# A change to a kernel

A Trainium2 kernel in Tile. Each change is traced through the code before it is run; then its result is given, and at the end why.

## The reference

~~~python
import math
import jax, jax.numpy as jnp
from jax import lax
import numpy as np
D_MODEL = 1024
BATCH = 1
SEQ = 512
DEPTH = 2
DEC_BATCH = 8
DEC_SEQ = 4
PAST_LEN = 4096
PAGE_SIZE = 128
N_RET_HEADS = 4
HD_QK = 128
HD_V = 256
D_RET_QK = N_RET_HEADS * HD_QK
D_RET_V = N_RET_HEADS * HD_V
D_CONV = 1024
CONV_W = 3
D_FF = 2816
CHUNK = 128
ROPE_BASE = 10000.0
NORM_EPS = 1e-6
N_NORMS = 6
IN_SIZES = (D_RET_QK, D_RET_QK, D_RET_V, D_RET_V, D_CONV, D_CONV, D_CONV, 2 * D_MODEL)
N_IN = sum(IN_SIZES)
kernel_name = "retention_shortconv_gated_hybrid_step"
def rmsnorm(x, g):
    xf = x.astype(jnp.float32)
    y = xf * lax.rsqrt(jnp.mean(xf * xf, axis=-1, keepdims=True) + NORM_EPS)
    return (y * g.astype(jnp.float32)).astype(x.dtype)
def head_rmsnorm(x):
    xf = x.astype(jnp.float32)
    return (xf * lax.rsqrt(jnp.mean(xf * xf, axis=-1, keepdims=True) + NORM_EPS)).astype(x.dtype)
def swiglu(x, w_up, w_down):
    gate, up = jnp.split(x @ w_up, 2, axis=-1)
    return (jax.nn.silu(gate) * up) @ w_down
def rotary(x, pos):
    d = x.shape[-1]
    half = d // 2
    inv_freq = ROPE_BASE ** (-(jnp.arange(half, dtype=jnp.float32) * 2.0 / d))
    ang = pos.astype(jnp.float32)[:, None] * inv_freq[None, :]
    cos = jnp.cos(ang)[None, :, None, :]
    sin = jnp.sin(ang)[None, :, None, :]
    xf = x.astype(jnp.float32)
    x1, x2 = xf[..., :half], xf[..., half:]
    return jnp.concatenate([x1 * cos - x2 * sin, x2 * cos + x1 * sin], axis=-1).astype(x.dtype)
def log_gammas():
    gam = 1.0 - jnp.exp(jnp.linspace(math.log(1.0 / 32), math.log(1.0 / 512), N_RET_HEADS, dtype=jnp.float32))
    return jnp.log(gam)
def retention(q, k, v, s0):
    B, T, H, _ = q.shape
    C = math.gcd(T, CHUNK)
    n = T // C
    lg = log_gammas()
    idx = jnp.arange(C, dtype=jnp.float32)
    diff = idx[:, None] - idx[None, :]
    dmat = jnp.where(diff[None] >= 0, jnp.exp(jnp.maximum(diff, 0.0)[None] * lg[:, None, None]), 0.0)
    xi = jnp.exp((idx[:, None] + 1.0) * lg[None, :])[None, :, :, None]
    zeta = jnp.exp((C - 1.0 - idx)[:, None] * lg[None, :])[None, :, :, None]
    g_chunk = jnp.exp(C * lg)[None, :, None, None]
    def to_chunks(t):
        return t.astype(jnp.float32).reshape(B, n, C, H, t.shape[-1]).transpose(1, 0, 2, 3, 4)
    def step(s, blk):
        qc, kc, vc = blk
        scores = jnp.einsum('bihd,bjhd->bhij', qc, kc) * dmat[None]
        inner = jnp.einsum('bhij,bjhe->bihe', scores, vc)
        cross = jnp.einsum('bihd,bhde->bihe', qc, s) * xi
        s_new = g_chunk * s + jnp.einsum('bjhd,bjhe->bhde', kc * zeta, vc)
        return s_new, inner + cross
    s_fin, o = lax.scan(step, s0.astype(jnp.float32), (to_chunks(q), to_chunks(k), to_chunks(v)))
    o = o.transpose(1, 0, 2, 3, 4).reshape(B, T, H, HD_V)
    return o.astype(v.dtype), s_fin.astype(s0.dtype)
def short_conv(a, buf, w):
    T = a.shape[1]
    full = jnp.concatenate([buf.astype(a.dtype), a], axis=1)
    z = sum(w[i] * full[:, i:i + T] for i in range(CONV_W))
    return z, full[:, -(CONV_W - 1):]
def mixer(u, pos, s0, buf0, w_in, conv_w, w_ret_out, w_conv_out, w_o):
    B, T, _ = u.shape
    proj = u @ w_in
    cuts = [int(c) for c in np.cumsum(IN_SIZES)[:-1]]
    q, k, v, g, bg, cg, xc, gates = jnp.split(proj, cuts, axis=-1)
    q = rotary(q.reshape(B, T, N_RET_HEADS, HD_QK), pos)
    k = rotary(k.reshape(B, T, N_RET_HEADS, HD_QK), pos) * (HD_QK ** -0.5)
    v = v.reshape(B, T, N_RET_HEADS, HD_V)
    o, s_new = retention(q, k, v, s0)
    o = head_rmsnorm(o).reshape(B, T, D_RET_V)
    o_ret = (jax.nn.silu(g) * o) @ w_ret_out
    z, buf_new = short_conv(cg * xc, buf0, conv_w)
    o_conv = (bg * z) @ w_conv_out
    gate_r, gate_c = jnp.split(jax.nn.sigmoid(gates), 2, axis=-1)
    merged = gate_r * o_ret + gate_c * o_conv
    return merged @ w_o, s_new, buf_new
def layer(x, pos, s0, buf0, norms, w_ffn1_up, w_ffn1_down, w_in, conv_w, w_ret_out, w_conv_out, w_o,
          w_ffn2_up, w_ffn2_down):
    h = x + 0.5 * rmsnorm(swiglu(rmsnorm(x, norms[0]), w_ffn1_up, w_ffn1_down), norms[1])
    m, s_new, buf_new = mixer(rmsnorm(h, norms[2]), pos, s0, buf0, w_in, conv_w, w_ret_out, w_conv_out, w_o)
    h = h + rmsnorm(m, norms[3])
    h = h + 0.5 * rmsnorm(swiglu(rmsnorm(h, norms[4]), w_ffn2_up, w_ffn2_down), norms[5])
    return h, s_new, buf_new
def setup_inputs(seed: int = 0) -> dict:
    key = jax.random.key(seed)
    ks = jax.random.split(key, 16)
    f32 = jnp.float32
    def nrm(k, shape, scale):
        return jax.random.normal(k, shape, f32) * scale
    return {
        "x_prompt": nrm(ks[0], (BATCH, SEQ, D_MODEL), 1.0),
        "x_sample": nrm(ks[1], (DEC_BATCH, DEC_SEQ, D_MODEL), 1.0),
        "state_ret": nrm(ks[2], (DEPTH, DEC_BATCH, N_RET_HEADS, HD_QK, HD_V), 1.0),
        "state_conv": nrm(ks[3], (DEPTH, DEC_BATCH, CONV_W - 1, D_CONV), 0.5),
        "norms": 1.0 + nrm(ks[4], (DEPTH, N_NORMS, D_MODEL), 0.05),
        "w_ffn1_up": nrm(ks[5], (DEPTH, D_MODEL, 2 * D_FF), D_MODEL ** -0.5),
        "w_ffn1_down": nrm(ks[6], (DEPTH, D_FF, D_MODEL), D_FF ** -0.5),
        "w_in": nrm(ks[7], (DEPTH, D_MODEL, N_IN), D_MODEL ** -0.5),
        "conv_w": nrm(ks[8], (DEPTH, CONV_W, D_CONV), CONV_W ** -0.5),
        "w_ret_out": nrm(ks[9], (DEPTH, D_RET_V, D_MODEL), D_RET_V ** -0.5),
        "w_conv_out": nrm(ks[10], (DEPTH, D_CONV, D_MODEL), D_CONV ** -0.5),
        "w_o": nrm(ks[11], (DEPTH, D_MODEL, D_MODEL), D_MODEL ** -0.5),
        "w_ffn2_up": nrm(ks[12], (DEPTH, D_MODEL, 2 * D_FF), D_MODEL ** -0.5),
        "w_ffn2_down": nrm(ks[13], (DEPTH, D_FF, D_MODEL), D_FF ** -0.5),
    }
def reference(x_prompt, x_sample, state_ret, state_conv, norms, w_ffn1_up, w_ffn1_down, w_in, conv_w,
              w_ret_out, w_conv_out, w_o, w_ffn2_up, w_ffn2_down):
    pos_p = jnp.arange(SEQ, dtype=jnp.int32)
    pos_s = PAST_LEN + jnp.arange(DEC_SEQ, dtype=jnp.int32)
    yp, ys = x_prompt, x_sample
    sp_list, bp_list, ss_list, bs_list = [], [], [], []
    for l in range(DEPTH):
        params = (norms[l], w_ffn1_up[l], w_ffn1_down[l], w_in[l], conv_w[l], w_ret_out[l], w_conv_out[l],
                  w_o[l], w_ffn2_up[l], w_ffn2_down[l])
        s0_p = jnp.zeros((BATCH, N_RET_HEADS, HD_QK, HD_V), x_prompt.dtype)
        b0_p = jnp.zeros((BATCH, CONV_W - 1, D_CONV), x_prompt.dtype)
        yp, sp, bp = layer(yp, pos_p, s0_p, b0_p, *params)
        ys, ss, bs = layer(ys, pos_s, state_ret[l], state_conv[l], *params)
        sp_list.append(sp); bp_list.append(bp); ss_list.append(ss); bs_list.append(bs)
    ret_state_prompt = jnp.stack(sp_list)
    conv_state_prompt = jnp.stack(bp_list)
    ret_state_sample = jnp.stack(ss_list)
    conv_state_sample = jnp.stack(bs_list)
    return (yp, ys, ret_state_prompt, conv_state_prompt, ret_state_sample, conv_state_sample)
_drawn_inputs = setup_inputs
def setup_inputs(seed=0):
    import zlib
    import numpy as np
    out = dict(_drawn_inputs(seed))
    spreads = {}
    factors = {}
    for name, (base, spread) in spreads.items():
        noise = np.random.default_rng([zlib.crc32(name.encode()), seed]).standard_normal(out[name].shape)
        drawn = base * np.exp(spread * noise) if base else spread * noise
        out[name] = __import__('jax').numpy.asarray(drawn.astype(out[name].dtype))
    for name, factor in factors.items():
        out[name] = (out[name] * factor).astype(out[name].dtype)
    return out
~~~

## The kernel

This version passes the check below. Parts that the changes do not touch are left out, as marked.

~~~python
import math
from contextlib import ExitStack
import numpy as np
import concourse.bass as bass
import concourse.tile as tile
from concourse import mybir
F32 = mybir.dt.float32
F32R = mybir.dt.float32r
AF = mybir.ActivationFunctionType
ALU = mybir.AluOpType
DM = 1024
SEQ = 512
DEPTH = 2
NB = 8
TS = 4
NS = NB * TS
NT = SEQ + NS
HALF = NT // 2
# ... lines 19 to 21 left out
DV = 256
DFF = 2816
P = 128
KT = DM // P
FT = DFF // P
PARTS = [(0, 8), (8, 15), (15, 22)]
# ... lines 28 to 42 stand in the diff
    return np.log(gam.astype(np.float64)).astype(np.float32)
def f32exp(x):
    return np.exp(x.astype(np.float32).astype(np.float64)).astype(np.float32)
def constant_table():
    c = np.zeros((P, C_END), np.float32)
    half = DQK // 2
# ... lines 49 to 52 left out
    c[:half, C_COS:C_COS + NT] = cos
    c[half:, C_COS:C_COS + NT] = cos
    c[:half, C_SIN:C_SIN + NT] = sin
    c[half:, C_SIN:C_SIN + NT] = -sin
    lg = log_gammas()
    idx = np.arange(P, dtype=np.float32)
    for h in range(NH):
        c[:, C_XI + h * P:C_XI + (h + 1) * P] = f32exp((idx + 1) * lg[h])[None, :]
        diff = idx[None, :] - idx[:, None]
        c[:, C_DM + h * P:C_DM + (h + 1) * P] = np.where(diff >= 0, f32exp(np.maximum(diff, 0) * lg[h]), 0)
        c[:, C_ZETA + h] = f32exp((P - 1 - idx) * lg[h])
        c[:, C_ZS + h * TS:C_ZS + (h + 1) * TS] = f32exp((TS - 1 - idx[:TS]) * lg[h])[None, :]
        row, col = np.arange(P) % NS, np.arange(NS)
        d = (col[None, :] % TS - row[:, None] % TS).astype(np.float32)
# ... lines 67 to 73 stand in the diff
    for b in range(NB):
        c[:, C_MB + b] = (np.arange(P) % NS) // TS == b
    c[:, C_NEG] = -((np.arange(P) // NS) % 2)
    return c
class Job:
    def __init__(self, w, mv, evac, before=None, after=None):
        self.w, self.mv, self.evac, self.before, self.after = w, mv, evac, before, after
class Trunk:
    def __init__(self, ctx, tc, a):
        self.tc, self.nc, self.a = tc, tc.nc, a
        self.cp = ctx.enter_context(tc.tile_pool(name="const", bufs=1))
        self.up = ctx.enter_context(tc.tile_pool(name="act", bufs=U_BUFS))
        self.tp = ctx.enter_context(tc.tile_pool(name="tmp", bufs=T_BUFS))
        self.wp = ctx.enter_context(tc.tile_pool(name="wts", bufs=1))
        self.pp = ctx.enter_context(tc.tile_pool(name="psum", bufs=1, space=bass.MemoryType.PSUM))
        self.uid = 0
        self.jobs = []
        self.n_loaded = self.n_prepped = 0
        self.raw, self.hl = {}, {}
        self.side = []
        self.clock = self.side_at = 0.0
    def name(self, s):
        self.uid += 1
        return f"{s}_{self.uid}"
    def u(self, s, dt=F32, shape=None):
        return self.up.tile(shape or [P, NT], dt, tag="u", name=self.name(s))
# ... lines 100 to 108 stand in the diff
        return slice(half * HALF, (half + 1) * HALF)
    def load(self, upto):
        while self.n_loaded < min(upto, len(self.jobs)):
            w = self.jobs[self.n_loaded].w
            n = w.shape[1]
            r = self.wp.tile([P, 1024], F32, tag="raw", bufs=RAW_BUFS, name=self.name("raw"))
# ... lines 115 to 121 stand in the diff
            r, n = self.raw.pop(i)
# ... lines 123 to 129 stand in the diff
    def mm(self, ps, w, x, start, stop):
        self.nc.tensor.matmul(out=ps[:, :HALF], lhsT=w, rhs=x, start=start, stop=stop)
    def step(self, i, k, nk, mv, banks):
        hi, lo = self.hl[i]
        ks = slice(k * P, (k + 1) * P)
        xh, xl = mv
        for half, ps in banks:
            self.mm(ps, hi[:, ks], xh[:, self.hs(half)], k == 0, False)
            self.mm(ps, hi[:, ks], xl[:, self.hs(half)], False, False)
        for half, ps in banks:
            self.mm(ps, lo[:, ks], xh[:, self.hs(half)], False, k == nk - 1)
        self.clock += 3 * len(banks) * 0.1157
    def run(self, i):
        j = self.jobs[i]
        self.prep(i + 1 + LOOK)
        if j.before:
            j.before()
        mv = j.mv()
        banks = [(0, self.ps()), (1, self.ps())]
        for k, m in enumerate(mv):
# ... lines 150 to 163 stand in the diff
            return
# ... lines 165 to 180 stand in the diff
        nc.scalar.activation(out=q, in_=y, func=AF.Square)
        nc.vector.scalar_tensor_tensor(out=q, in0=ps[:, :HALF], scalar=-0.5 / d, in1=q, op0=ALU.mult, op1=ALU.mult)
        nc.vector.scalar_tensor_tensor(out=out[:, self.hs(half)], in0=q, scalar=1.5, in1=y, op0=ALU.add, op1=ALU.mult)
    def split(self, hi, lo, x, sl):
        self.nc.scalar.activation(out=hi[:, sl], in_=x[:, sl], func=AF.Copy)
# ... lines 186 to 196 stand in the diff
        up, down = a["w_up"], a["w_down"]
        jobs = []
        ph["y"] = {}
        for pi, (p0, p1) in enumerate(PARTS):
            hh = {}
            def pair(i, hh=hh):
                st = {}
                def mv():
                    return list(zip(ph["xh"], ph["xl"]))
# ... lines 206 to 222 stand in the diff
            def dn(m, pi=pi, p0=p0, p1=p1, hh=hh):
                last = pi == len(PARTS) - 1
                def mv():
                    return [hh[i] for i in range(p0, p1)]
                def ev(half, ps):
                    s = self.hs(half)
                    if pi == 0:
                        if half == 0:
                            ph["y"][m] = self.u("y")
                        nc.scalar.activation(out=ph["y"][m][:, s], in_=ps[:, :HALF], func=AF.Copy)
                    else:
                        y = ph["y"][m][:, s]
                        nc.vector.tensor_tensor(out=y, in0=ps[:, :HALF], in1=y, op=ALU.add)
                        if last:
                            self.y_stats(ph, m, half)
                return Job(down[l, n, m, :, p0 * P:p1 * P], mv, ev)
            jobs += [dn(m) for m in range(KT)]
        return jobs
# ... lines 241 to 247 stand in the diff
        w = a["w_in"]
        jobs = []
        ret, rhl, bz, bzhl, rm, mhl = {}, {}, {}, {}, {}, {}
        ph["y"] = {}
        ph["ret"] = ret
        def mv():
            return list(zip(ph["xh"], ph["xl"]))
        def rot(half, ps, dst, s):
            sl = self.hs(half)
            t = self.t("rot")
            d = dst[:, sl]
            cr, sr = ph["cosr"], ph["sinr"]
            nc.vector.scalar_tensor_tensor(out=d, in0=ps[:, :HALF], scalar=s, in1=cr[:, sl], op0=ALU.mult, op1=ALU.mult)
            for o, i in ((slice(64, 128), slice(0, 64)), (slice(0, 64), slice(64, 128))):
                nc.vector.scalar_tensor_tensor(out=t[o, :], in0=ps[i, :HALF], scalar=s, in1=sr[i, sl],
                                               op0=ALU.mult, op1=ALU.mult)
            nc.vector.tensor_tensor(out=d, in0=d, in1=t, op=ALU.add)
        def head(h):
            st = {"h": h, "v": {}, "sg": {}}
            def ev_q(half, ps):
                if half == 0:
                    st["q"] = self.u("q")
                rot(half, ps, st["q"], 1.0)
            def ev_k(half, ps):
                if half == 0:
                    st["k"] = self.u("k")
                rot(half, ps, st["k"], QK_SCALE)
            def ev_v(e):
                def ev(half, ps):
                    if half == 0:
                        st["v"][e] = self.u("v")
# ... lines 279 to 296 left out
        def conv(f):
            st = {}
            def ev_cg(half, ps):
                t = st[half] = self.t("cg")
                nc.vector.tensor_tensor(out=t, in0=ps[:, :HALF], in1=ph["r2"][:, self.hs(half)], op=ALU.mult)
            def ev_xc(half, ps):
                if half == 0:
                    A = st["A"] = self.u("A")
                    S = st["S"] = self.tp.tile([P, NB, 6], F32, tag="as", bufs=2, name=self.name("as"))
                    nc.gpsimd.memset(A[:, 0:2], 0.0)
                    nc.gpsimd.tensor_copy(S[:, :, 0:2], ph["sc"][:, f])
                A, S = st["A"], st["S"]
# ... lines 309 to 312 left out
                if half == 1:
# ... lines 314 to 317 left out
                    cw = [self.cw[:, (l * 3 + i) * KT + f:(l * 3 + i) * KT + f + 1] for i in range(3)]
# ... lines 319 to 327 left out
            def ev_bg(half, ps):
                s = self.hs(half)
                t = self.t("bg")
                nc.vector.tensor_tensor(out=t, in0=ps[:, :HALF], in1=ph["r"][:, s], op=ALU.mult)
                nc.vector.tensor_tensor(out=st["z"][:, s], in0=st["z"][:, s], in1=t, op=ALU.mult)
                if half == 1:
                    bz[f] = st["z"]
                    if f >= 3:
                        split_bz(f)
            return [Job(w[l, I_CG + f], mv, ev_cg), Job(w[l, I_XC + f], mv, ev_xc), Job(w[l, I_BG + f], mv, ev_bg)]
        def split_bz(f):
            bzhl[f] = (self.u("bh", F32R), self.u("bl", F32R))
            self.split(*bzhl[f], bz.pop(f), slice(0, NT))
        def split_ret(f):
            rhl[f] = (self.u("rh", F32R), self.u("rl", F32R))
            self.split(*rhl[f], ret.pop(f), slice(0, NT))
        def out_pair(m, wi, wo, hl, last):
            st = {}
            def ev_gate(half, ps):
                if half == 0:
                    st["g"] = self.u("gate")
                s = self.hs(half)
                g = st["g"][:, s]
                nc.vector.tensor_tensor(out=g, in0=ps[:, :HALF], in1=ph["r"][:, s], op=ALU.mult)
                nc.scalar.activation(out=g, in_=g, func=AF.Sigmoid)
            def ev_out(half, ps):
                s = self.hs(half)
                g = st["g"][:, s]
                nc.vector.tensor_tensor(out=g, in0=ps[:, :HALF], in1=g, op=ALU.mult)
# ... lines 357 to 367 stand in the diff
                split_ret(f)
# ... lines 369 to 374 stand in the diff
                    ph["y"][m] = self.u("y")
                nc.scalar.activation(out=ph["y"][m][:, self.hs(half)], in_=ps[:, :HALF], func=AF.Copy)
                self.y_stats(ph, m, half)
            return Job(a["w_o"][l, m], lambda: [mhl[f] for f in range(KT)], ev)
        def out_states():
# ... lines 380 to 387 stand in the diff
        jobs[first].before = ready_ret
        first = len(jobs)
        for f in range(3, KT):
            jobs += conv(f)
        jobs[first].before = ready_conv
# ... lines 393 to 403 stand in the diff
    def mix_tables(self, ph, half):
        nc, s = self.nc, self.hs(half)
# ... lines 406 to 412 stand in the diff
        q, k, v, sg = st["q"], st["k"], st["v"], st["sg"]
        ident = self.c(C_ID, P)
        gam4 = float(self.g_sample[h])
        gamc = float(self.g_chunk[h])
        S = slice(SEQ, NT)
# ... lines 418 to 420 left out
        def every_b(at):
            return self.c(at, TS).unsqueeze(1).to_broadcast([P, NB, TS])
        kz, qx = self.tp.tile([P, NS], F32, tag="s", bufs=4, name=self.name("kz")), None
        nc.vector.tensor_tensor(out=bj(kz), in0=bj(k[:, S]), in1=every_b(C_ZS + h * TS), op=ALU.mult)
# ... lines 425 to 428 left out
        nc.vector.tensor_tensor(out=k4[:, :, 1], in0=kb, in1=k4[:, :, 0].bitcast(F32), op=ALU.subtract)
        for e in range(2):
# ... lines 431 to 433 left out
            nc.vector.tensor_tensor(out=v4[:, 1], in0=vb, in1=v4[:, 0].bitcast(F32), op=ALU.subtract)
        kr = self.u("kr")
        nc.vector.tensor_copy(kr[:, 0:128].rearrange("p (i t) -> p i t", i=4), k[:, S].unsqueeze(1).to_broadcast([P, 4, NS]))
        qx = self.tp.tile([P, NS], F32, tag="s", bufs=4, name=self.name("qx"))
        nc.vector.tensor_tensor(out=bj(qx), in0=bj(q[:, S]), in1=every_b(C_XI + h * P), op=ALU.mult)
        qm = self.qm.rearrange("p (b c) -> p b c", c=P + TS)
        nc.vector.tensor_copy(qm[:, :, 0:TS], bj(qx))
        nc.vector.tensor_tensor(out=qm[:, :, NS:NS + TS], in0=bj(qx), in1=qm[:, :, 0:TS].bitcast(F32), op=ALU.subtract)
# ... lines 442 to 444 left out
        def split_state(g):
            hi, lo = d["hl", g] = self.u("s0h", F32R, [P, 2, DV]), self.u("s0l", F32R, [P, 2, DV])
# ... lines 447 to 450 left out
        def s_transposes():
# ... lines 452 to 464 left out
        def s_scores():
# ... lines 466 to 476 left out
        def s_group(g):
            px, py = self.misc(), self.misc()
            hi, lo = d.pop(("hl", g))
            n = 0
            for b in range(2):
                lhsT = self.qm[:, (2 * g + b) * P:(2 * g + b + 1) * P]
                for x in (hi, lo):
                    nc.tensor.matmul(out=px[:, :DV], lhsT=lhsT, rhs=x[:, b], start=n == 0, stop=n == 3 and g != 0)
                    n += 1
            if g == 0:
                nc.tensor.matmul(out=px[:, :DV], lhsT=self.l1, rhs=d["v4"][:, :DV], start=False, stop=True)
            for b in range(2):
                nc.tensor.matmul(out=py[:, b * DV:(b + 1) * DV], lhsT=d["kb", g // 2][:, (2 * g + b) % 4],
                                 rhs=d["v4"][:, :DV], start=True, stop=True)
            self.clock += 0.7
            oc = d["oc"][:64, :DV]
            if g == 0:
                nc.scalar.activation(out=oc, in_=px[:64, :DV], func=AF.Copy)
            else:
                nc.vector.tensor_tensor(out=oc, in0=px[:64, :DV], in1=oc, op=ALU.add)
            s0 = d.pop(("s0", g))
            flat = s0.rearrange("p b e -> p (b e)")
            nc.vector.scalar_tensor_tensor(out=flat, in0=flat, scalar=gam4, in1=py, op0=ALU.mult, op1=ALU.add)
            nc.gpsimd.dma_start(out=a["ret_s"][l, 2 * g:2 * g + 2, h].rearrange("b d e -> d b e"), in_=s0)
            if g + 2 < 4:
                load_state(g + 2)
            if g + 1 < 4:
                split_state(g + 1)
            if g == 1:
                k_masks(1)
        def p_tk():
# ... lines 508 to 513 left out
        def p_tv(i):
            ps = self.misc()
            for c in range(2):
                for e in range(2):
                    at = (2 * i + c) * P
                    nc.tensor.transpose(ps[:, (2 * c + e) * P:(2 * c + e + 1) * P], v[e][:, at:at + P], ident)
            self.clock += 0.44
            d["vn", i] = self.u("vn")
            nc.scalar.activation(out=d["vn", i][:, :SEQ], in_=ps, func=AF.Copy)
        def p_scores():
# ... lines 524 to 536 left out
        def vn(c, e0, e1):
            at = (c % 2) * DV
# ... lines 539 to 541 left out
        def p_states(i):
            ps = self.misc()
            for c in (2 * i, 2 * i + 1):
                nc.tensor.matmul(out=ps[:, (c % 2) * DV:(c % 2 + 1) * DV], lhsT=d["kn"][:, c * P:(c + 1) * P],
                                 rhs=vn(c, 0, DV), start=True, stop=True)
            self.clock += 0.87
            d["S", i] = self.u("S")
            for c in (2 * i, 2 * i + 1):
                u = ps[:, (c % 2) * DV:(c % 2 + 1) * DV]
                if c == 0:
                    nc.vector.tensor_copy(state(1), u)
                else:
                    nc.vector.scalar_tensor_tensor(out=state(c + 1), in0=state(c), scalar=gamc, in1=u,
                                                   op0=ALU.mult, op1=ALU.add)
            if i == 1:
                nc.gpsimd.dma_start(out=a["ret_p"][l, h], in_=state(4))
        def p_out(e):
            ps = self.misc()
            for c in range(4):
                cs = slice(c * P, (c + 1) * P)
                nc.tensor.matmul(out=ps[:, cs], lhsT=vn(c, e * P, (e + 1) * P), rhs=d["sc"][:, cs],
                                 start=True, stop=c == 0)
                if c:
                    nc.tensor.matmul(out=ps[:, cs], lhsT=state(c)[:, e * P:(e + 1) * P], rhs=d["qx"][:, cs],
                                     start=False, stop=True)
            self.clock += 1.52
            d["o", e] = self.u("o")
            nc.scalar.activation(out=d["o", e][:, :SEQ], in_=ps, func=AF.Copy)
        def s_out():
            ps = self.misc()
            for e in range(2):
                nc.tensor.matmul(out=ps[:, e * P:(e + 1) * P], lhsT=d["oc"][:64, e * P:(e + 1) * P],
                                 rhs=self.c(C_SEL, P, 64), start=True, stop=True)
            self.clock += 0.44
            d["acc"] = self.u("hacc")
            q1 = self.u("hsq")
            for e in range(2):
                nc.scalar.activation(out=d["o", e][:, S], in_=ps[:, e * P:e * P + NS], func=AF.Copy)
            nc.scalar.activation(out=d["acc"], in_=d["o", 0], func=AF.Square)
            nc.scalar.activation(out=q1, in_=d["o", 1], func=AF.Square)
            nc.vector.scalar_tensor_tensor(out=d["acc"], in0=q1, scalar=EPS * DV / P, in1=d["acc"],
                                           op0=ALU.add, op1=ALU.add)
            for e in range(2):
                nc.gpsimd.tensor_tensor(out=sg[e], in0=d["o", e], in1=sg[e], op=ALU.mult)
        def h_norm():
            rh = self.u("rh")
            for half in range(2):
                self.rstd(d["acc"], half, rh, DV)
            for e in range(2):
                nc.vector.tensor_tensor(out=sg[e], in0=sg[e], in1=rh, op=ALU.mult)
# ... lines 592 to 681 stand in the diff
        self.g_chunk = f32exp(np.float32(P) * lg)
        self.g_sample = f32exp(np.float32(TS) * lg)
        self.const = self.cp.tile([P, C_END], F32, tag="ct", name="ct")
        self.par = self.cp.tile([P, DEPTH * 6 * KT], F32, tag="par", name="par")
        self.cw = self.cp.tile([P, DEPTH * 3 * KT], F32, tag="cw", name="cw")
# ... lines 687 to 707 stand in the diff
        for ph in phases:
# ... lines 709 to 727 stand in the diff
        with tc.manual_schedule():
            t.trunk()
def tiles_of(w):
    *b, k, m = w.shape
    w = w.reshape(*b, k // P, P, m // P, P)
    n = len(b)
    return np.ascontiguousarray(w.transpose(*range(n), n + 2, n + 1, n, n + 3)).reshape(*b, m // P, P, k)
def kernel(**inputs):
# ... lines 736 to 738 left out
    x = np.concatenate([i["x_prompt"].reshape(SEQ, DM), i["x_sample"].reshape(NS, DM)], 0)
    arrays = {
        "x": np.ascontiguousarray(x.T).reshape(KT, P, NT),
        "state_ret": np.ascontiguousarray(i["state_ret"]),
        "state_conv": np.ascontiguousarray(
            i["state_conv"].reshape(DEPTH, NB, 2, KT, P).transpose(0, 4, 3, 1, 2)),
        "norms": np.ascontiguousarray(i["norms"].reshape(DEPTH * 6 * KT, P).T),
        "conv_w": np.ascontiguousarray(i["conv_w"].reshape(DEPTH * 3 * KT, P).T),
        "consts": constant_table(),
# ... lines 748 to 754 left out
    outs = {
        "y": (KT, P, NT),
        "ret_p": (DEPTH, NH, DQK, DV),
        "ret_s": (DEPTH, NB, NH, DQK, DV),
        "conv_out": (DEPTH, P, KT, 18),
# ... lines 760 to 777 left out
~~~

## The check

Each version is built for the chip and then run in the instruction-level simulator with its race detector on. The run must end, and the outputs must be finite and agree with the reference within bounds. A version can fail by a data race, a semaphore race, a deadlock, NaN or inf, wrong values, a read of memory that it has not written, or a refusal by the build. The simulator fills memory that was never written with NaN and refuses most reads of bytes that still belong to an earlier tile. Tile gives a tile its slot at its first write; tiles of one tag take their slots in the order in which the code first writes them, while other ready work may be reordered; a deadlock over slots is found when the kernel is built.

## Change 1, to the kernel above

~~~diff
--- before.py
+++ after.py
@@ -28,15 +28,16 @@
 EPS = 1e-6
 QK_SCALE = DQK ** -0.5
 C_COS, C_SIN, C_XI, C_DM = 0, 544, 1088, 1600
-C_ID, C_ONE, C_SEL = 2112, 2240, 2368
-C_ZETA, C_ZS, C_MS, C_MB, C_NEG = 2496, 2500, 2516, 2644, 2652
-C_END = 2656
+C_ID, C_SEL = 2112, 2240
+C_ZETA, C_ZS, C_MS, C_MB, C_NEG = 2368, 2372, 2388, 2516, 2524
+C_END = 2528
 I_Q, I_K, I_V, I_G, I_BG, I_CG, I_XC, I_GR, I_GC = 0, 4, 8, 16, 24, 32, 40, 48, 56
 RAW_BUFS = 3
 HL_BUFS = 6
 LOOK = 4
-U_BUFS = 57
-T_BUFS = 8
+U_BUFS = 47
+T_BUFS = 12
+TAIL = 5
 def log_gammas():
     lin = np.linspace(math.log(1.0 / 32), math.log(1.0 / 512), NH, dtype=np.float32)
     gam = np.float32(1.0) - np.exp(lin.astype(np.float64)).astype(np.float32)
@@ -67,7 +68,6 @@
         same = (col[None, :] // TS == row[:, None] // TS) & (d >= 0)
         c[:, C_MS + h * NS:C_MS + (h + 1) * NS] = np.where(same, f32exp(np.maximum(d, 0) * lg[h]), 0)
     c[:, C_ID:C_ID + P] = np.eye(P)
-    c[:, C_ONE:C_ONE + P] = 1
     for i in range(NS):
         c[i, C_SEL + i] = 1
         c[NS + i, C_SEL + i] = 1
@@ -100,9 +100,9 @@
     def t(self, s, dt=F32):
         return self.tp.tile([P, HALF], dt, tag="t", name=self.name(s))
     def ps(self):
-        return self.pp.tile([P, 512], F32, tag="mm", bufs=6, name=self.name("mm"))
+        return self.pp.tile([P, 512], F32, tag="mm", bufs=4, name=self.name("mm"))
     def misc(self):
-        return self.pp.tile([P, 512], F32, tag="misc", bufs=2, name=self.name("misc"))
+        return self.pp.tile([P, 512], F32, tag="misc", bufs=4, name=self.name("misc"))
     def c(self, at, n, rows=P):
         return self.const[:rows, at:at + n]
     def hs(self, half):
@@ -115,7 +115,7 @@
             self.nc.sync.dma_start(out=r[:, :n], in_=w)
             self.raw[self.n_loaded] = (r, n)
             self.n_loaded += 1
-    def prep(self, upto):
+    def prep(self, upto, eng=None):
         while self.n_prepped < min(upto, len(self.jobs)):
             i = self.n_prepped
             self.load(i + 1)
@@ -123,7 +123,7 @@
             hi = self.wp.tile([P, 1024], F32R, tag="whi", bufs=HL_BUFS, name=self.name("whi"))
             lo = self.wp.tile([P, 1024], F32R, tag="wlo", bufs=HL_BUFS, name=self.name("wlo"))
             self.nc.scalar.activation(out=hi[:, :n], in_=r[:, :n], func=AF.Copy)
-            self.nc.vector.tensor_tensor(out=lo[:, :n], in0=r[:, :n], in1=hi[:, :n].bitcast(F32), op=ALU.subtract)
+            (eng or self.nc.vector).tensor_tensor(out=lo[:, :n], in0=r[:, :n], in1=hi[:, :n].bitcast(F32), op=ALU.subtract)
             self.hl[i] = (hi, lo)
             self.n_prepped += 1
             self.load(i + 1 + RAW_BUFS)
@@ -150,14 +150,17 @@
             self.step(i, k, len(mv), m, banks)
             self.tick()
         for half, ps in banks:
-            j.evac(half, ps)
+            self.evac(j, half, ps)
         if j.after:
             j.after()
+    def evac(self, j, half, ps):
+        rest = j.evac(half, ps)
+        if rest:
+            rest()
     def tick(self, drain=False):
         while self.side and (drain or self.clock - self.side_at >= self.side[0][0]):
             self.side.pop(0)[1]()
-            self.side_at = self.clock
-    def square_sum(self, acc, half, src, f, pool=True):
+    def square_sum(self, acc, half, src, f, later=None):
         nc = self.nc
         if f == 0:
             nc.scalar.activation(out=acc[:, self.hs(half)], in_=src, func=AF.Square)
@@ -165,16 +168,19 @@
         q = self.t("sq")
         nc.scalar.activation(out=q, in_=src, func=AF.Square)
         a = acc[:, self.hs(half)]
-        if f == KT - 1:
+        if f < KT - 1:
+            nc.gpsimd.tensor_tensor(out=a, in0=a, in1=q, op=ALU.add)
+            return
+        def last():
             nc.vector.scalar_tensor_tensor(out=a, in0=q, scalar=EPS * DM / P, in1=a, op0=ALU.add, op1=ALU.add)
-        elif pool:
-            nc.gpsimd.tensor_tensor(out=a, in0=a, in1=q, op=ALU.add)
+        if later is None:
+            last()
         else:
-            nc.vector.tensor_tensor(out=a, in0=a, in1=q, op=ALU.add)
+            later.append(last)
     def rstd(self, acc, half, out, d):
         nc = self.nc
         ps = self.misc()
-        nc.tensor.matmul(out=ps[:, :HALF], lhsT=self.c(C_ONE, P), rhs=acc[:, self.hs(half)], start=True, stop=True)
+        nc.tensor.matmul(out=ps[:, :HALF], lhsT=self.ones, rhs=acc[:, self.hs(half)], start=True, stop=True)
         self.clock += 0.457
         y, q = self.t("y0"), self.t("yq")
         nc.scalar.activation(out=y, in_=ps[:, :HALF], func=AF.Abs_reciprocal_sqrt, scale=1.0 / d)
@@ -186,11 +192,6 @@
         self.nc.vector.tensor_tensor(out=lo[:, sl], in0=x[:, sl], in1=hi[:, sl].bitcast(F32), op=ALU.subtract)
     def gain(self, l, n, f):
         return self.par[:, (l * 6 + n) * KT + f:(l * 6 + n) * KT + f + 1]
-    def scaled_split(self, hi, lo, f, half, g):
-        nc, s = self.nc, self.hs(half)
-        nc.scalar.activation(out=hi[:, s], in_=self.x[f][:, s], func=AF.Copy, scale=g)
-        nc.vector.scalar_tensor_tensor(out=lo[:, s], in0=self.x[f][:, s], scalar=g, in1=hi[:, s].bitcast(F32),
-                                       op0=ALU.mult, op1=ALU.subtract)
     def ffn_jobs(self, ph):
         nc, a = self.nc, self.a
         l, n = ph["l"], ph["n"]
@@ -206,17 +207,19 @@
                 def ev_gate(half, ps):
                     g = st[half] = self.t("sg")
                     nc.vector.tensor_tensor(out=g, in0=ps[:, :HALF], in1=ph["r"][:, self.hs(half)], op=ALU.mult)
-                    nc.scalar.activation(out=g, in_=g, func=AF.Silu)
+                    return lambda: nc.scalar.activation(out=g, in_=g, func=AF.Silu)
                 def ev_up(half, ps):
                     if half == 0:
                         hh[i] = (self.u("hh", F32R), self.u("hl", F32R))
                     s = self.hs(half)
                     t = self.t("tu")
                     nc.vector.tensor_tensor(out=t, in0=ps[:, :HALF], in1=ph["r"][:, s], op=ALU.mult)
-                    nc.vector.tensor_tensor(out=t, in0=t, in1=st[half], op=ALU.mult)
                     hi, lo = hh[i]
-                    nc.scalar.activation(out=hi[:, s], in_=t, func=AF.Copy)
-                    nc.vector.tensor_tensor(out=lo[:, s], in0=t, in1=hi[:, s].bitcast(F32), op=ALU.subtract)
+                    def rest():
+                        nc.vector.tensor_tensor(out=t, in0=t, in1=st[half], op=ALU.mult)
+                        nc.scalar.activation(out=hi[:, s], in_=t, func=AF.Copy)
+                        nc.vector.tensor_tensor(out=lo[:, s], in0=t, in1=hi[:, s].bitcast(F32), op=ALU.subtract)
+                    return rest
                 return [Job(up[l, n, i], mv, ev_gate), Job(up[l, n, FT + i], mv, ev_up)]
             for i in range(p0, p1):
                 jobs += pair(i)
@@ -241,7 +244,8 @@
     def y_stats(self, ph, m, half):
         if m == 0 and half == 0:
             ph["yacc"] = self.u("yacc")
-        self.square_sum(ph["yacc"], half, ph["y"][m][:, self.hs(half)], m)
+        later = ph.setdefault("last", []) if half else None
+        self.square_sum(ph["yacc"], half, ph["y"][m][:, self.hs(half)], m, later)
     def mix_jobs(self, ph):
         nc, a = self.nc, self.a
         l = ph["l"]
@@ -357,11 +361,17 @@
                 if not last:
                     rm[m] = st["g"]
                     return
-                if half == 0:
+                if half == 0 and (m < 3 or m == KT - 1):
                     mhl[m] = (self.u("mh", F32R), self.u("ml", F32R))
                 nc.vector.tensor_tensor(out=g, in0=rm[m][:, s], in1=g, op=ALU.add)
-                self.split(*mhl[m], st["g"], s)
+                if m in mhl:
+                    self.split(*mhl[m], st["g"], s)
+                else:
+                    rm[m] = st["g"]
             return [Job(w[l, wi + m], mv, ev_gate), Job(wo[l, m], lambda: [hl[f] for f in range(KT)], ev_out)]
+        def square_r():
+            ph["r2"] = self.u("r2")
+            nc.gpsimd.tensor_tensor(out=ph["r2"], in0=ph["r"], in1=ph["r"], op=ALU.mult)
         def ready_ret():
             self.tick(drain=True)
             for f in range(KT):
@@ -369,6 +379,10 @@
         def ready_conv():
             for f in range(3):
                 split_bz(f)
+        def ready_merged():
+            for m in range(3, KT - 1):
+                mhl[m] = (self.u("mh", F32R), self.u("ml", F32R))
+                self.split(*mhl[m], rm.pop(m), slice(0, NT))
         def wo(m):
             def ev(half, ps):
                 if half == 0:
@@ -380,8 +394,10 @@
             nc.gpsimd.dma_start(out=a["conv_out"][l], in_=ph["cs"])
         for h in range(NH):
             jobs += head(h)
+        first = len(jobs)
         for f in range(3):
             jobs += conv(f)
+        jobs[first].before = square_r
         first = len(jobs)
         for m in range(KT):
             jobs += out_pair(m, I_GR, a["w_ret_out"], rhl, False)
@@ -393,11 +409,12 @@
         jobs[-1].after = out_states
         for m in range(KT):
             jobs += out_pair(m, I_GC, a["w_conv_out"], bzhl, True)
+        jobs[-1].before = ready_merged
         jobs += [wo(m) for m in range(KT)]
         return jobs
     def mix_start(self, ph):
         nc, l = self.nc, ph["l"]
-        ph["cosr"], ph["sinr"], ph["r2"] = self.u("cosr"), self.u("sinr"), self.u("r2")
+        ph["cosr"], ph["sinr"] = self.u("cosr"), self.u("sinr")
         ph["sc"] = self.tp.tile([P, KT, NB, 2], F32, tag="sc", bufs=1, name=self.name("sc"))
         ph["cs"] = self.tp.tile([P, KT, 18], F32, tag="cs", bufs=1, name=self.name("cs"))
         nc.gpsimd.dma_start(out=ph["sc"], in_=self.a["state_conv"][l])
@@ -406,7 +423,6 @@
         r = ph["r"][:, s]
         nc.vector.tensor_tensor(out=ph["cosr"][:, s], in0=r, in1=self.c(C_COS, NT)[:, s], op=ALU.mult)
         nc.vector.tensor_tensor(out=ph["sinr"][:, s], in0=r, in1=self.c(C_SIN, NT)[:, s], op=ALU.mult)
-        nc.gpsimd.tensor_tensor(out=ph["r2"][:, s], in0=r, in1=r, op=ALU.mult)
     def retention(self, ph, st):
         nc, a = self.nc, self.a
         h, l = st["h"], ph["l"]
@@ -592,90 +608,167 @@
                 ph["ret"][2 * h + e] = sg[e]
             d.clear()
         self.side_at = self.clock
-        self.side += [(1.5, s_transposes), (1.0, s_scores)]
-        self.side += [(2.0, lambda g=g: s_group(g)) for g in range(4)]
-        self.side += [(1.5, p_tk), (1.0, lambda: p_tv(0)), (1.0, lambda: p_tv(1)), (1.0, p_scores),
-                      (1.0, lambda: p_states(0)), (1.0, lambda: p_states(1)),
-                      (2.0, lambda: p_out(0)), (1.5, lambda: p_out(1)), (1.5, s_out), (4.0, h_norm)]
-    def run_part(self, i, half):
-        j = self.jobs[i]
-        mv = j.mv()
+        self.side += [(1.5, s_transposes), (3.0, p_tk), (4.5, s_scores), (6.0, lambda: p_tv(0)), (7.5, lambda: s_group(0)),
+                      (9.0, lambda: p_tv(1)), (11.5, lambda: s_group(1)), (13.0, p_scores), (15.5, lambda: s_group(2)),
+                      (17.0, lambda: p_states(0)), (19.5, lambda: s_group(3)), (21.0, lambda: p_states(1)),
+                      (24.0, lambda: p_out(0)), (26.5, lambda: p_out(1)), (29.0, s_out), (34.0, h_norm)]
+    def run_part(self, i, half, mid=None, at=0):
+        mv = self.jobs[i].mv()
         ps = self.ps()
         for k, m in enumerate(mv):
             self.step(i, k, len(mv), m, [(half, ps)])
+            if mid and k == at:
+                mid()
         return ps
-    def post_chain(self, ph, nxt, f, half):
-        nc, s = self.nc, self.hs(half)
-        t = self.t("yg")
-        nc.vector.scalar_tensor_tensor(out=t, in0=ph["y"][f][:, s], scalar=self.gpost(ph, f), in1=ph["ry"][:, s],
-                                       op0=ALU.mult, op1=ALU.mult)
-        nc.vector.tensor_tensor(out=self.x[f][:, s], in0=self.x[f][:, s], in1=t, op=ALU.add)
-        if nxt is None:
-            nc.sync.dma_start(out=self.a["y"][f, :, s], in_=self.x[f][:, s])
-        else:
-            self.pre_chain(nxt, f, half)
-    def pre_chain(self, nxt, f, half):
-        if half == 0:
-            if f == 0:
-                nxt["xh"], nxt["xl"] = [], []
-                nxt["acc"], nxt["r"] = self.u("acc"), self.u("r")
-            nxt["xh"].append(self.u("xh", F32R))
-            nxt["xl"].append(self.u("xl", F32R))
-        self.scaled_split(nxt["xh"][f], nxt["xl"][f], f, half, self.gain(nxt["l"], nxt["pre"], f))
-        self.square_sum(nxt["acc"], half, self.x[f][:, self.hs(half)], f)
     def gpost(self, ph, f):
         at = (ph["l"] * 3 + ph["pre"] // 2) * KT + f
         return self.gp[:, at:at + 1]
-    def head_jobs(self, nxt, i0, half, mid=None):
-        banks = [self.ps() for _ in range(3)]
+    def pre_tiles(self, nxt):
+        nxt["acc"], nxt["r"] = self.u("acc"), self.u("r")
+        nxt["xh"] = [self.u("xh", F32R) for _ in range(KT)]
+        nxt["xl"] = [self.u("xl", F32R) for _ in range(KT)]
+    def pre_hi(self, nxt, f, half):
+        s = self.hs(half)
+        self.nc.scalar.activation(out=nxt["xh"][f][:, s], in_=self.x[:, f, s], func=AF.Copy,
+                                  scale=self.gain(nxt["l"], nxt["pre"], f))
+    def pre_lo(self, nxt, f, half):
+        s = self.hs(half)
+        self.nc.vector.scalar_tensor_tensor(
+            out=nxt["xl"][f][:, s], in0=self.x[:, f, s], scalar=self.gain(nxt["l"], nxt["pre"], f),
+            in1=nxt["xh"][f][:, s].bitcast(F32), op0=ALU.mult, op1=ALU.subtract)
+    def pre_sum(self, nxt, f, half):
+        self.square_sum(nxt["acc"], half, self.x[:, f, self.hs(half)], f)
+    def chain(self, ph, nxt, half):
+        nc, s = self.nc, self.hs(half)
+        ts = {}
+        def scale(f):
+            t = ts[f] = self.t("yg")
+            nc.vector.scalar_tensor_tensor(out=t, in0=ph["y"][f][:, s], scalar=self.gpost(ph, f), in1=ph["ry"][:, s],
+                                           op0=ALU.mult, op1=ALU.mult)
+        def add(f):
+            x = self.x[:, f, s]
+            nc.vector.tensor_tensor(out=x, in0=x, in1=ts.pop(f), op=ALU.add)
+            if nxt is None:
+                nc.sync.dma_start(out=self.a["y"][f, :, s], in_=x)
+            else:
+                self.pre_hi(nxt, f, half)
+        def finish(f):
+            self.pre_lo(nxt, f, half)
+            self.pre_sum(nxt, f, half)
+        plan = [(f, 0, scale, f) for f in range(KT)]
+        plan += [(f + 1, 1, add, f) for f in range(KT)]
+        if nxt is not None:
+            plan += [(f + 2, 2, finish, f) for f in range(KT)]
+        at = 0
+        for t, _, fn, f in sorted(plan, key=lambda p: p[:2]):
+            if int(t) > at:
+                yield int(t)
+                at = int(t)
+            fn(f)
+        yield at + 1
+    def head_jobs(self, nxt, i0, half, hooks):
+        banks = [self.ps() if 3 * half + n < 4 else self.misc() for n in range(3)]
         for k in range(KT):
             for n in range(3):
                 self.step(i0 + n, k, KT, (nxt["xh"][k], nxt["xl"][k]), [(half, banks[n])])
-            if mid and k == 1:
-                mid()
+            if k in hooks:
+                hooks[k]()
         return banks
     def boundary(self, ph, nxt, i):
-        tail = [i, i + 1, i + 2]
-        self.prep(i + 3)
+        pool = self.nc.gpsimd
+        tail = [i + n for n in range(TAIL)]
+        self.prep(i + HL_BUFS)
+        self.nc.scalar.preload_act_table(AF.Abs_reciprocal_sqrt)
+        ph["ry"] = self.u("ry")
         for n in tail:
-            self.jobs[n].evac(0, self.run_part(n, 0))
-        self.prep(i + 5)
-        self.jobs[tail[0]].evac(1, self.run_part(tail[0], 1))
-        ph["ry"] = self.u("ry")
-        self.rstd(ph["yacc"], 0, ph["ry"], DM)
-        ps1 = self.run_part(tail[1], 1)
-        ps2 = self.run_part(tail[2], 1)
-        for f in range(KT):
-            self.post_chain(ph, nxt, f, 0)
-            if f == 2:
-                self.jobs[tail[1]].evac(1, ps1)
-            if f == 4:
-                self.jobs[tail[2]].evac(1, ps2)
+            self.evac(self.jobs[n], 0, self.run_part(n, 0))
+        parts = [self.run_part(tail[0], 1, lambda: self.rstd(ph["yacc"], 0, ph["ry"], DM), 5)]
+        parts += [self.run_part(n, 1) for n in tail[1:]]
+        self.evac(self.jobs[tail[0]], 1, parts[0])
+        if nxt is not None:
+            self.pre_tiles(nxt)
+        for step in self.chain(ph, nxt, 0):
+            if step % 2 == 0 and 0 < step // 2 < TAIL:
+                self.evac(self.jobs[tail[step // 2]], 1, parts[step // 2])
+                self.prep(min(i + HL_BUFS + step // 2, i + TAIL + 3))
+        def mid():
+            ph["last"].pop()()
+            self.rstd(ph["yacc"], 1, ph["ry"], DM)
+            for step in self.chain(ph, nxt, 1):
+                if step == 3 and nxt is not None:
+                    self.prep(i + TAIL + 4, pool)
         if nxt is None:
-            self.rstd(ph["yacc"], 1, ph["ry"], DM)
-            for f in range(KT):
-                self.post_chain(ph, nxt, f, 1)
-            return
-        self.prep(i + 6)
-        def mid():
-            self.rstd(ph["yacc"], 1, ph["ry"], DM)
-            for f in range(KT):
-                self.post_chain(ph, nxt, f, 1)
-        self.enter(nxt, i + 3, mid)
-    def enter(self, nxt, i0, mid):
+            mid()
+        else:
+            self.enter(nxt, i + TAIL, {3: mid})
+    def enter(self, nxt, i0, hooks):
+        nc = self.nc
         if nxt["kind"] == "mix":
             self.mix_start(nxt)
-        banks = [self.head_jobs(nxt, i0, 0, mid)]
-        self.rstd(nxt["acc"], 0, nxt["r"], DM)
-        def tables():
-            self.rstd(nxt["acc"], 1, nxt["r"], DM)
-        banks.append(self.head_jobs(nxt, i0, 1))
-        tables()
+        def free(banks):
+            ts = []
+            for ps in banks:
+                t = self.t("out")
+                nc.scalar.activation(out=t, in_=ps[:, :HALF], func=AF.Copy)
+                ts.append(t)
+            return ts
+        outs = [free(self.head_jobs(nxt, i0, 0, hooks))]
+        self.prep(i0 + 5, nc.gpsimd)
+        outs.append(free(self.head_jobs(nxt, i0, 1, {1: lambda: self.rstd(nxt["acc"], 0, nxt["r"], DM)})))
+        self.prep(i0 + 6)
+        self.rstd(nxt["acc"], 1, nxt["r"], DM)
+        self.prep(i0 + 7)
         for half in range(2):
             if nxt["kind"] == "mix":
                 self.mix_tables(nxt, half)
             for n in range(3):
-                self.jobs[i0 + n].evac(half, banks[half][n])
+                self.evac(self.jobs[i0 + n], half, outs[half][n])
+    def begin(self, ph):
+        nc, a = self.nc, self.a
+        nc.sync.dma_start(out=self.par, in_=a["norms"])
+        xin = a["x"].rearrange("f p t -> p f t")
+        raw = [self.wp.tile([P, 1024], F32, tag="raw", bufs=RAW_BUFS, name=self.name("raw")) for _ in range(3)]
+        hl = self.hl
+        for n in range(3):
+            hl[n] = (self.wp.tile([P, 1024], F32R, tag="whi", bufs=HL_BUFS, name=self.name("whi")),
+                     self.wp.tile([P, 1024], F32R, tag="wlo", bufs=HL_BUFS, name=self.name("wlo")))
+        self.pre_tiles(ph)
+        A, B = self.hs(0), self.hs(1)
+        for g in range(2):
+            fs, ks = slice(4 * g, 4 * g + 4), slice(512 * g, 512 * g + 512)
+            nc.sync.dma_start(out=self.x[:, fs, A], in_=xin[:, fs, A])
+            for n in range(3):
+                nc.sync.dma_start(out=raw[n][:, ks], in_=self.jobs[n].w[:, ks])
+        for g in range(2):
+            fs = slice(4 * g, 4 * g + 4)
+            nc.sync.dma_start(out=self.x[:, fs, B], in_=xin[:, fs, B])
+        self.n_loaded = self.n_prepped = 3
+        for g in range(2):
+            ks = slice(512 * g, 512 * g + 512)
+            for n in range(4):
+                self.pre_hi(ph, 4 * g + n, 0)
+                self.pre_lo(ph, 4 * g + n, 0)
+                if n < 3:
+                    hi, lo = hl[n]
+                    nc.scalar.activation(out=hi[:, ks], in_=raw[n][:, ks], func=AF.Copy)
+                    nc.vector.tensor_tensor(out=lo[:, ks], in0=raw[n][:, ks], in1=hi[:, ks].bitcast(F32), op=ALU.subtract)
+        self.load(6)
+        for f in range(KT):
+            self.pre_sum(ph, f, 0)
+        for f in range(KT):
+            self.pre_hi(ph, f, 1)
+            self.pre_lo(ph, f, 1)
+        self.prep(4)
+        for f in range(KT):
+            self.pre_sum(ph, f, 1)
+        self.enter(ph, 0, {})
+        nc.sync.dma_start(out=self.const, in_=a["consts"])
+        nc.sync.dma_start(out=self.cw, in_=a["conv_w"])
+        for l in range(DEPTH):
+            for n, s in ((0, 0.5), (1, 1.0), (2, 0.5)):
+                src = self.par[:, (l * 6 + 2 * n + 1) * KT:(l * 6 + 2 * n + 2) * KT]
+                nc.vector.tensor_scalar(out=self.gp[:, (l * 3 + n) * KT:(l * 3 + n + 1) * KT], in0=src, scalar1=s,
+                                        scalar2=None, op0=ALU.mult)
     def trunk(self):
         nc, a = self.nc, self.a
         lg = log_gammas()
@@ -687,21 +780,11 @@
         self.gp = self.cp.tile([P, DEPTH * 3 * KT], F32, tag="gp", name="gp")
         self.qm = self.cp.tile([P, NB * (P + TS)], F32R, tag="qm", name="qm")
         self.l1 = self.cp.tile([P, P], F32R, tag="l1", name="l1")
-        nc.scalar.dma_start(out=self.par, in_=a["norms"])
-        self.x = []
-        for f in range(KT):
-            x = self.u("x")
-            nc.scalar.dma_start(out=x, in_=a["x"][f])
-            self.x.append(x)
-        nc.scalar.dma_start(out=self.const, in_=a["consts"])
-        nc.scalar.dma_start(out=self.cw, in_=a["conv_w"])
+        self.x = self.cp.tile([P, KT, NT], F32, tag="x", name="x")
+        self.ones = self.cp.tile([P, P], F32, tag="ones", name="ones")
+        nc.gpsimd.memset(self.ones, 1.0)
         nc.gpsimd.memset(self.qm.bitcast(F32), 0.0)
         nc.gpsimd.memset(self.l1.bitcast(F32), 0.0)
-        for l in range(DEPTH):
-            for n, s in ((0, 0.5), (1, 1.0), (2, 0.5)):
-                src = self.par[:, (l * 6 + 2 * n + 1) * KT:(l * 6 + 2 * n + 2) * KT]
-                nc.vector.tensor_scalar(out=self.gp[:, (l * 3 + n) * KT:(l * 3 + n + 1) * KT], in0=src, scalar1=s,
-                                        scalar2=None, op0=ALU.mult)
         phases, starts = [], []
         for l in range(DEPTH):
             phases += [dict(kind="ffn", l=l, n=0, pre=0), dict(kind="mix", l=l, pre=2), dict(kind="ffn", l=l, n=1, pre=4)]
@@ -709,19 +792,12 @@
             starts.append(len(self.jobs))
             self.jobs += self.mix_jobs(ph) if ph["kind"] == "mix" else self.ffn_jobs(ph)
         starts.append(len(self.jobs))
-        self.load(RAW_BUFS)
-        first = phases[0]
-        for half in range(2):
-            for f in range(KT):
-                self.pre_chain(first, f, half)
-            if half == 0:
-                self.prep(3)
-        self.enter(first, 0, None)
+        self.begin(phases[0])
         for n, ph in enumerate(phases):
             i1 = starts[n + 1]
-            for i in range(starts[n] + 3, i1 - 3):
+            for i in range(starts[n] + 3, i1 - TAIL):
                 self.run(i)
-            self.boundary(ph, phases[n + 1] if n + 1 < len(phases) else None, i1 - 3)
+            self.boundary(ph, phases[n + 1] if n + 1 < len(phases) else None, i1 - TAIL)
 def build(nc, dram):
     with tile.TileContext(nc) as tc, ExitStack() as ctx:
         t = Trunk(ctx, tc, dram)
~~~

### Trace

1. The diff, hunk by hunk.
- Constants: `C_ONE` goes, later offsets fall by 128, `C_END` 2656 to 2528; `U_BUFS` 57 to 47, `T_BUFS` 8 to 12, new `TAIL = 5`.
- PSUM: tag "mm" 6 to 4, tag "misc" 2 to 4.
- `prep` gains `eng`; `evac` runs a returned `rest`; `tick` stops resetting `side_at`.
- `square_sum` gains `later`; `rstd` uses `self.ones`; `scaled_split` goes.
- FFN: `ev_gate` and `ev_up` return closures.
- Mixer: `ev_out` makes `mhl` only for m in 0..2 and 7, else stores `rm[m]`; `ready_merged` splits m 3..6; `square_r` makes `r2` late.
- Retention: the side times become absolute and the order is interleaved.
- Boundary, `enter`, `head_jobs`: rewritten; `chain`, `pre_*` and `begin` are new.
- `trunk`: `x` becomes one const tile [P, 8, 544], `ones` is new.

2. Space. "u" is 2176 B per slot, "t" 1088 B.
- Before: 57×2176 = 124032, 8×1088 = 8704, weights 15×4096 = 61440, const 10624+384+192+192+4224+512 = 16128. Sum 210304.
- After: 47×2176 = 102272, 12×1088 = 13056, weights 61440, const 10112+384+192+192+4224+512+17408+512 = 33536. Sum 210304.

The sums are equal byte for byte, and the printed small tags ("s", "as", "sc", "cs") do not change, so space does not grow. PSUM is 4+4 = 8 tiles of 2 KiB, the 8 banks the Trainium skill gives per partition.

3. Table offsets. 2112+128 = 2240 (`C_SEL`), +128 = 2368, +4 = 2372, +16 = 2388, +128 = 2516, +8 = 2524, +4 = 2528. No overlap. `self.ones` is written by the GpSimd memset before any `rstd`.

4. FFN closures. `evac` calls `rest()` straight after `j.evac`, so in `run` the order is unchanged. `g`, `t`, `hi`, `lo` and `half` are locals of each call, so late binding does no harm.

5. `begin`. `par` is loaded before `pre_hi` reads `gain`. Both 512-column groups of `raw[0..2]` are loaded, and `hi`/`lo` cover columns 0..1023. `enter(ph, 0, {})` handles an FFN phase, which reads neither `const` nor `gp`; both are filled right after it, before the first boundary. All bytes have a writer.

6. "mm" at the boundary: does the fifth `run_part(n, 1)` need a fifth bank of four? Yes: `parts` holds five tiles before `self.evac(self.jobs[tail[0]], 1, parts[0])`. That evacuation reads only `parts[0]`, on ACT or DVE, and needs nothing from `parts[4]`. TensorE waits for it and goes on, so there is no cycle. Within `parts[0]`, `rstd` of half 0 uses "misc" and the finished half-0 sums. Steps 2, 4, 6, 8 of `chain` evacuate tails 1..4 before `enter` takes three "mm" tiles. Half 1 there takes one "mm" and two "misc", and the hook `rstd` takes one more "misc": 3 of 4.

7. Weights: `prep(i + 6)` fills jobs i..i+5 in six slots. Job i+6 takes job i's slot after `run_part(i, 1)`, which precedes it in the code. Head jobs i+5..i+7 are ready by `min(..., i + TAIL + 3)`. Closed.

8. `later`: for half 1, m = 7 appends one closure, at the evacuation of tail[4] in step 8. `mid` pops it before `rstd(ph["yacc"], 1, ...)`. The list is not empty there, and half 0 calls `last()` at once.

9. "u" liveness against 47. FFN: 16 (`xh`, `xl`) + r + 8 y + 16 hh = 41. Mixer at the last first-round pair: 16 + r + r2 + 3 bz + 16 rhl + 8 rm = 45. Second round, m = 2: 17 + 16 bzhl + 6 rm + 4 mhl + 1 gate + 2 = 46. At `ready_merged`, the last gate job has finished with `xh`, `xl` and `r`, so the 8 new tiles fit. At the boundary after the mixer: 16 mhl + 8 y + yacc + ry + 18 = 44. The retention overlap adds up to about 41 from the printed tiles; some helper lines are left out. No overflow appears.

10. Side order. `s_scores` (4.5) still precedes `s_group(0)` (7.5); `p_tk` and `p_tv` precede `p_states`; group 3 (19.5) precedes `s_out` (29.0). A head is six jobs of 8×6×0.1157 = 5.55, about 33, plus the side clock, so 34.0 is reached about within the next head. `ready_ret` drains what remains. The relative order inside each chain is kept.

11. "t" liveness against 12. `free` holds six tiles, two more go to `rstd` or to gate and up temporaries. Each evacuation releases one of the six. Closed.

12. `ready_merged` sits on the last `ev_out` job, before its matmuls, and runs after the `ev_out` of m = 3..6. It pops `rm[3..6]`, and `ev_out` of m = 7 makes `mhl[7]`, so the `wo` jobs find all eight. Presence is settled; the values in `rm[3..6]` remain to be traced.

13. `ev_out` with `last` true, m = 3, run by hand. On entry `rm[3]` is the first-round tile R = gate_r·o_ret, and `st["g"]` is G = gate_c.
- Half 0, columns 0..271: G = ps·G, then `tensor_tensor(out=g, in0=rm[m][:, s], in1=g, op=ALU.add)` gives R + G. `3 in mhl` is false, so `rm[m] = st["g"]` runs: `rm[3]` now names G.
- Half 1, columns 272..543: G = ps·G, then `in0=rm[m][:, s]` is looked up again and names G itself. The add computes G + G.

Is the store held back until half 1? No: the `else: rm[m] = st["g"]` has no test of `half`, and `ev_out` is printed whole.

14. Effect. For m = 3, 4, 5, 6 and tokens 272..543, merged is 2·gate_c·o_conv instead of gate_r·o_ret + gate_c·o_conv. `run` evacuates half 0 then half 1, so this holds on every schedule. For m = 0..2 and 7, `m in mhl` is true, `rm[m]` is kept and the sum is right. In the first round the same store happens for both halves with the same tile, harmlessly. The values are finite, and R's bytes in half 1 are simply never read.

15. Reach: 512 of 1024 merged features are wrong on half of the tokens, among them all 32 sample tokens (columns 512..543). They pass through `w_o` and `rmsnorm` into the residual, then into layer 2's states and `y`. The error is of the order of the values, far beyond a rounding bound.

16. Weighing. The slot, bank and weight counts close on the printed lines; the remaining risk is the fifth "mm" tile and the unprinted retention helpers. The rebinding of `rm[m]` between the halves is certain and raises no error in build or simulation. The forecast is that the build and run end and the comparison fails on finite values.

Verdict before the run: it gives wrong values (chance of passing: 3 in 100).

### Result

The version gave wrong values.

~~~text
output 0 (1, 512, 1024): relative error 3.522e-01 (under 2e-2 is asked for); farthest at (0, 287, 179): 1.521876573562622 for -3.5527095794677734
output 1 (8, 4, 1024): relative error 5.281e-01 (under 2e-2 is asked for); farthest at (1, 1, 831): 4.822164535522461 for 0.38336676359176636
output 2 (2, 1, 4, 128, 256): relative error 2.946e-01 (under 2e-2 is asked for); farthest at (1, 0, 3, 60, 94): -0.051943838596343994 for 2.555995464324951
output 3 (2, 1, 2, 1024): relative error 3.025e-01 (under 2e-2 is asked for); farthest at (1, 0, 0, 755): 2.102476119995117 for -0.3926388621330261
output 4 (2, 8, 4, 128, 256): relative error 6.663e-02 (under 2e-2 is asked for); farthest at (1, 2, 3, 83, 83): -0.06633192300796509 for -0.7175065875053406
output 5 (2, 8, 2, 1024): relative error 3.478e-01 (under 2e-2 is asked for); farthest at (1, 4, 0, 834): 0.515882134437561 for -3.197181224822998
~~~

## Trying a fix

Step 13 found this fault. Its columns 272..543 include the farthest prompt token of output 0, 287, and every sample token of output 1, at 3.522e-01 and 5.281e-01 relative error. `rm[m]` must keep the first-round tile until half 1 has read it.

~~~diff
--- before.py
+++ after.py
@@ -367,5 +367,5 @@
                 if m in mhl:
                     self.split(*mhl[m], st["g"], s)
-                else:
+                elif half == 1:
                     rm[m] = st["g"]
             return [Job(w[l, wi + m], mv, ev_gate), Job(wo[l, m], lambda: [hl[f] for f in range(KT)], ev_out)]
~~~

Both halves now add the first-round tile, and `rm[3..6]` name the merged tiles before `ready_merged` pops them. The old tile lives one add longer, but no "u" tile is first written between the two halves for m = 3..6, so the slot order should not deadlock. The remaining risk is a second wrong value, hidden behind the large errors, in the reordered retention or the boundary; the printed lines show none. Chance of passing: 93 in 100.

The patched version passed the check.

The patched version passed the check; it was not run on a chip. The patch cures the fault: in `ev_out`, both halves of m = 3 to 6 now read the first-round tile, and `ready_merged` still makes the deferred split. It adds no instruction and gives up no part of the change. The pass shows no slot deadlock and no second wrong value beyond the bounds. The printed code shows no other place to mend.

## Why change 1 failed

The deciding rule is in the code: `rm[m]` is looked up while the program is being built, so a store made at half 0 changes the operands emitted for half 1. The emitted add therefore has wrong operands, and a chip would compute the same wrong sum. Before the change every m was split into `mhl` at once, and `rm[m]` was stored only in the first round, where nothing reads it between the halves.

The trace in hindsight. Step 13 decided it, by running `ev_out` for m = 3 through both halves and finding that the store has no test of `half`. Steps 14 and 15 give the right reach: 4×128 = 512 features, columns 272 to 543.

Recounted and holding: the 210304 B of step 2, the 45 and 46 "u" tiles in the mixer and the 44 at the boundary of step 9, and the 5.55 per job, about 33 per head, of step 10.

The "about 41" for the retention overlap in step 9 rests partly on left-out helper lines. The failing version reached finite outputs and the patched version passed, so the doubts over the fifth "mm" tile and the unprinted retention helpers became no failure in this check.

To carry over. When a change defers work by storing a tile back into a dictionary inside a callback that runs once per half, run the callback for both halves and check which tile each later lookup of that entry returns.
